# A change to a kernel

A Trainium2 kernel in raw Bass. Each change is traced through the code before it is run; then its result is given, and at the end why.

## The inputs

From the reference program:

~~~python
D_MODEL = 1024
BATCH = 1
SEQ = 512
DEPTH = 2
GRID_W = 64
CTX_LEN = 256
EPS = 1e-6
ROPE_BASE = 10000.0
Q_BLOCK = 128
NEG_INF = -1e30
A_HEADS = 4
A_NOPE = 128
A_ROPE = 64
A_V = 128
A_Q_RANK = 256
A_KV_RANK = 128
B_HEADS = 8
B_KV_HEADS = 2
B_HD = 64
WINDOW = 128
C_HEADS = 4
C_DK = 64
C_DV = 128
C_DECAY_RANK = 16
C_DECAY_TEMP = 16.0
C_CHUNK = 64
D_HEADS = 4
D_KV_HEADS = 2
D_HD = 128
N_BRANCH = 4
BRANCH_W = 512
D_FF = 4 * D_MODEL
A_COLS = A_Q_RANK + A_KV_RANK + A_ROPE
B_COLS = (B_HEADS + 2 * B_KV_HEADS) * B_HD
C_COLS = 2 * C_HEADS * C_DK + 2 * C_HEADS * C_DV + 2 * C_DECAY_RANK
D_COLS = (D_HEADS + 2 * D_KV_HEADS) * D_HD
GATE_COLS = N_BRANCH * D_MODEL
IN_SPLITS = (A_COLS, B_COLS, C_COLS, D_COLS, GATE_COLS)
IN_COLS = A_COLS + B_COLS + C_COLS + D_COLS + GATE_COLS
kernel_name = 'hybrid_parallel_mixer_flow_block'
_drawn_inputs = setup_inputs
def setup_inputs(seed: int = 0) -> dict:
    key = jax.random.key(seed)
    ks = jax.random.split(key, 24)
    f32 = jnp.float32
    L, D = DEPTH, D_MODEL
    def nrm(k, shape, scale):
        return jax.random.normal(k, shape, f32) * scale
    def gain(k, shape):
        return 1.0 + 0.05 * jax.random.normal(k, shape, f32)
    return {
        'x': nrm(ks[0], (BATCH, SEQ, D), 1.0),
        'c': nrm(ks[1], (BATCH, D), 1.0),
        'ctx': nrm(ks[2], (BATCH, CTX_LEN, D), 1.0),
        'c_ctx': nrm(ks[3], (D,), 1.0),
        'ada_w': nrm(ks[4], (L, D, 6 * D), 0.5 * D ** -0.5),
        'ada_b': nrm(ks[5], (L, 6 * D), 0.01),
        'norm1_w': gain(ks[6], (L, D)),
        'norm2_w': gain(ks[7], (L, D)),
        'w_in': nrm(ks[8], (L, D, IN_COLS), D ** -0.5),
        'mla_q_norm_w': gain(ks[9], (L, A_Q_RANK)),
        'mla_w_uq': nrm(ks[10], (L, A_Q_RANK, A_HEADS * (A_NOPE + A_ROPE)), A_Q_RANK ** -0.5),
        'mla_kv_norm_w': gain(ks[11], (L, A_KV_RANK)),
        'mla_w_ukv': nrm(ks[12], (L, A_KV_RANK, A_HEADS * (A_NOPE + A_V)), A_KV_RANK ** -0.5),
        'swa_sink': nrm(ks[13], (L, B_HEADS), 1.0),
        'gla_w_decay': nrm(ks[14], (L, 2, C_DECAY_RANK, C_HEADS * C_DK), C_DECAY_RANK ** -0.5),
        'gla_b_decay': nrm(ks[15], (L, 2, C_HEADS * C_DK), 0.01),
        'gla_norm_w': gain(ks[16], (L, C_DV)),
        'gqa_q_norm_w': gain(ks[17], (L, D_HD)),
        'gqa_k_norm_w': gain(ks[18], (L, D_HD)),
        'w_branch': nrm(ks[19], (L, N_BRANCH, BRANCH_W, D), BRANCH_W ** -0.5),
        'w_o': nrm(ks[20], (L, D, D), D ** -0.5),
        'mlp_w1': nrm(ks[21], (L, D, D_FF), D ** -0.5),
        'mlp_w2': nrm(ks[22], (L, D_FF, D), D_FF ** -0.5),
        'final_norm_w': gain(ks[23], (D,)),
    }
def setup_inputs(seed=0):
    import zlib
    import numpy as np
    out = dict(_drawn_inputs(seed))
    spreads = {}
    factors = {'norm1_w': 3.5,
     'mla_q_norm_w': 8.0,
     'mla_kv_norm_w': 8.0,
     'swa_sink': 64.0,
     'gla_b_decay': 8.0,
     'gla_norm_w': 7.152,
     'gqa_q_norm_w': 8.0,
     'gqa_k_norm_w': 8.0}
    for name, (base, spread) in spreads.items():
        noise = np.random.default_rng([zlib.crc32(name.encode()), seed]).standard_normal(out[name].shape)
        drawn = base * np.exp(spread * noise) if base else spread * noise
        out[name] = __import__('jax').numpy.asarray(drawn.astype(out[name].dtype))
    for name, factor in factors.items():
        out[name] = (out[name] * factor).astype(out[name].dtype)
    return out
~~~

## The kernel

This version passes the check below. Parts that the changes do not touch are left out, as marked.

~~~python
import numpy as np
import concourse.bass as bass
from concourse import mybir
from contextlib import ExitStack, contextmanager
P = 128
D_MODEL, SEQ, CTX, DEPTH, GRID_W = 1024, 512, 256, 2, 64
T = SEQ + CTX
KT = D_MODEL // P
NB, LB = T // P, SEQ // P
EPS, ROPE_BASE, NEG_INF = 1e-6, 10000.0, -1e30
A_HEADS, A_NOPE, A_ROPE, A_V, A_Q_RANK, A_KV_RANK = 4, 128, 64, 128, 256, 128
B_HEADS, B_KV, B_HD, WINDOW = 8, 2, 64, 128
# ... lines 13 to 15 left out
N_BRANCH, BRANCH_W, D_FF = 4, 512, 4096
BK = BRANCH_W // P
FF_GROUPS = D_FF // D_MODEL
LEVELS = (64, 32, 16, 8, 4, 2, 1)
# ... lines 20 to 28 left out
BRANCHES = "CABD"
BRANCH_INDEX = {"A": 0, "B": 1, "C": 2, "D": 3}
ADA_TILES = 6 * D_MODEL // P
ADA_FIRST = 2 * KT
ADA_PER_GROUP = ADA_TILES // (D_FF // D_MODEL)
N_GATE = N_BRANCH * KT
MOD_SHIFT1, MOD_SCALE1, MOD_GATE1, MOD_SHIFT2, MOD_SCALE2, MOD_GATE2 = (KT * n for n in range(6))
PROJ = {
    "C": [("r", h) for h in range(4)] + [("misc", 0), ("q", 0), ("q", 1), ("k", 0), ("k", 1)] + [("v", h) for h in range(4)],
    "A": [("cq", 0), ("cq", 1), ("ckv", 0)],
    "B": [("q", j) for j in range(4)] + [("k", 0), ("v", 0)],
    "D": [("q", j) for j in range(4)] + [("k", 0), ("k", 1), ("v", 0), ("v", 1)],
# ... lines 41 to 48 stand in the diff
    COL[_name] = N_COLS
    N_COLS += _n
class Signal:
    def __init__(self, sem, unit=1, half=False, credit=0):
        self.sem, self.unit, self.half, self.credit = sem, unit, half, credit
class Counts:
    def __init__(self, eng):
        self.eng, self.turn, self.jobs, self.rates, self.taken, self.body = eng, None, 0, {}, {}, {}
    def per_turn(self, sig):
        return self.rates.get(sig, self.jobs // 2 if sig.half else self.jobs)
    def next(self, sig, n=1):
        if self.turn is None:
            self.taken[sig] = self.taken.get(sig, 0) + n
            return self.taken[sig] * sig.unit + sig.credit
        self.body[sig] = self.body.get(sig, 0) + n
        first = (self.taken.get(sig, 0) + self.body[sig]) * sig.unit + sig.credit
        return self.turn * (self.per_turn(sig) * sig.unit) + first
# ... lines 66 to 74 left out
    def loop(self, turns, jobs, rates={}):
# ... lines 76 to 88 left out
    def next(self, slot, sig):
        free = self.last(slot)
        self.declared[sig] = self.declared.get(sig, 0) + 1
        self.held[slot] = (sig.sem, self.declared[sig] + sig.credit)
        return free
    def job_before_last(self, counts, x, sig):
        before = self.declared.get(sig, 0) + sig.credit - 1 + x
# ... lines 96 to 98 left out
        for k, slot in enumerate(last_two):
            self.held[slot] = (sig.sem, self.declared[sig] + sig.credit - 1 + k)
def build(nc, w_ada, w8, w_gate, w_merge, xT, cvec, cols_d, small_d, wdec_d, tabs_d, const_d, glamask_d, winmask_d, out):
# ... lines 102 to 104 left out
    with ctx:
# ... lines 106 to 112 left out
        def rows(name, first, n, dt=f32):
            return at(name, [n, T], dt, first * ROW)
        R_X, R_H, R_M, R_Y, R_S = 0, KT, 3 * KT, 4 * KT, 5 * KT
        X = rows("X", R_X, KT)
        Hh, Hl = rows("Hh", R_H, KT, f32r), rows("Hl", R_H + KT, KT, f32r)
# ... lines 118 to 137 left out
        raw, wh, wl = [], [], []
# ... lines 139 to 143 left out
        ada_g_raw = [at(f"ada_g_raw{k}", [KT, P], f32, offset + k * D_MODEL * 4) for k in range(2)]
        offset += 2 * D_MODEL * 4
        mod_g_t = [at(f"mod_g_t{k}", [P], f32, offset + k * P * 4) for k in range(2)]
        offset += 2 * P * 4
        logits_out = at("logits_out", [T], f32, offset)
# ... lines 149 to 158 left out
        ident, sel = ident_all[:, 0:P], ident_all[:, P:P + 2]
# ... lines 160 to 163 left out
        mod = const("mod", [ADA_TILES, 2])
# ... lines 165 to 173 left out
        slot = [ctx.enter_context(nc.psum_tensor(f"slot{k}", [P, 1024], f32)) for k in range(4)]
        unit_at, values_at = [slot[2][:, 0:SEQ], slot[2][:, SEQ:2 * SEQ]], slot[3][:, 0:SEQ]
        level_at = [slot[2][:, 0:SEQ], slot[2][:, SEQ:2 * SEQ]]
# ... lines 177 to 182 stand in the diff
            return Signal(ctx.enter_context(nc.semaphore(name)), **kw)
# ... lines 184 to 188 left out
        ada_g_full = [sig(f"ada_g_full{k}", unit=16) for k in range(2)]
        ada_read = sig("ada_read")
        high_done, low_done = sig("high_done"), sig("low_done")
        job_done = sig("job_done")
        logits_copied, logits_saved = sig("logits_copied"), sig("logits_saved", unit=16)
        logits_back = [sig(f"logits_back{k}", unit=16) for k in range(2)]
        part_done, ada_g_copied, column_ready, column_read = sig("part_done"), sig("ada_g_copied"), sig("column_ready"), sig("column_read")
# ... lines 196 to 228 left out
        def col(layer, name, k=0):
# ... lines 230 to 253 left out
            return C_HEADS if branch == "C" else sum(t["last"] for t in attention_tiles(branch, layer))
# ... lines 255 to 260 left out
            return [(x, min(x + 3, n)) for x in range(0, n, 3)]
# ... lines 262 to 268 stand in the diff
                cut = end if layer else min(end - 1, first + (2 * (end - first) + 2) // 3)
                for part, a, b in ((0, first, cut), (1, cut, end)):
                    for h in range(a, b):
                        steps[h].append((j, part, (h - a) * KT // (b - a), (h - a + 1) * KT // (b - a)))
# ... lines 273 to 278 stand in the diff
        EARLY_COPIES = sum(kind != "r" for kind, _ in PROJ["C"][:EARLY])
# ... lines 280 to 309 left out
        def output_parts(branch, tile, dst):
            if branch == "B":
                g, n = tile["g"], tile["n"]
# ... lines 313 to 323 stand in the diff
            def tile(src, dst, full, p, size):
                sp.dma_start(dst[p][:, 0:size, :], src).then_inc(full[p].sem, 16)
            for dst, src in ((cv[:, :], cvec), (cols[:, :, :], cols_d), (ident_all[:, :], const_d)):
                sp.dma_start(dst, src).then_inc(consts_in.sem, 16)
            for k in range(2):
                half = slice(k * KT // 2, (k + 1) * KT // 2)
                sp.dma_start(X[:, half, :], xT[:, half, :]).then_inc(x_first[k].sem, 16)
            for c in range(FIRST_PIECES):
# ... lines 332 to 338 stand in the diff
                    sp.wait_ge(low_done.sem, jobs - 1)
                tile(src, raw, raw_full, jobs % 2, size)
                jobs += 1
            def ada_tile(layer, g):
                if layer:
# ... lines 344 to 389 stand in the diff
            for k in range(KT):
                sp.wait_ge(out_ready.sem, k + 1)
                sp.dma_start(out[:, k, :], M[:, k, 0:SEQ]).then_inc(out_saved.sem, 16)
            sp.wait_ge(out_saved.sem, 16 * KT)
        @block.gpsimd
        def _(pool):
            w = Counts(pool)
            def modulation_tiles(first):
                with pool.Fori(0, ADA_TILES // 2) as turn:
                    for k in range(2):
                        pool.wait_ge(ada_read.sem, turn * 2 + (first + k - 1))
                        pool.dma_start(ada_raw[k][:, :, :], w_ada[turn * 2 + (first + k)]).then_inc(ada_full[k].sem, 16)
            def tables(b, layer):
                if b == "C":
                    pool.dma_start(tab[64:64 + 2 * C_RANK, 0:C_HEADS * P], wdec_d[layer]).then_inc(tab_in.sem, 16)
                else:
                    pool.dma_start(tab[:, :], tabs_d[1 if b == "D" else 0]).then_inc(tab_in.sem, 16)
# ... lines 407 to 420 left out
                        pool.wait_ge(copied.sem, w.next(copied, COPIES["C"] + (OTHER_COPIES if layer else 0)))
# ... lines 422 to 441 left out
        def _(pe):
            w, slots = Counts(pe), Slots(init_done)
            jobs = [0]
            parts_done = [0]
            def mm(dst, lhsT, rhs, start=True, stop=True):
                return pe.matmul(dst, lhsT, rhs, start=start, stop=stop)
            def split_product(dst, w_high, w_low, x_high, x_low, n, kts, per_k=None, w_at=0):
                for lo, hi in chunks(n):
                    for k in range(kts):
                        if per_k is not None and lo == 0:
                            pe.wait_ge(per_k.sem, w.next(per_k))
                        for a, (wp, xp) in enumerate(((w_high, x_high), (w_high, x_low), (w_low, x_high))):
                            last = mm(dst[:, lo:hi], wp[:, w_at + k, :], xp[:, k, lo:hi],
                                      start=k == 0 and a == 0, stop=k == kts - 1 and a == 2)
                return last
# ... lines 457 to 501 left out
            def modulation_in(dst, full, tile):
                pe.wait_ge(full.sem, w.next(full))
                for k in range(KT):
                    strip = slice(32 * (k % 4), 32 * (k % 4 + 1))
                    last = mm(dst[strip, :], cs_wide[:, k, :], tile[:, k, :], start=k < 4, stop=k >= 4)
                last.then_inc(ada_read.sem, 1)
# ... lines 508 to 524 left out
            def later_gate(layer, g, part, first_k, end_k):
                p = jobs[0] % 2
                if first_k == 0:
                    if part == 0:
                        pe.wait_ge(low_done.sem, w.next(low_done))
                    if parts_done[0] > 0:
                        pe.wait_ge(logits_copied.sem, parts_done[0])
                    if part == 0 and layer == 0 and g > 0:
                        pe.wait_ge(ada_g_copied.sem, g)
                        if g > 1:
                            pe.wait_ge(column_read.sem, g - 1)
                    if part == 1:
                        modulation_in(later_ada, ada_g_full[g % 2], ada_g_raw[g % 2])
                        if g > 0:
                            mm(later_cols, mod_g_t[(g - 1) % 2][:, :], sel)
                dst, lo, hi = (later[:, 0:SEQ], 0, SEQ) if part == 0 else (later[:, 0:CTX], SEQ, T)
                for k in range(first_k, end_k):
                    for a, (wp, xp) in enumerate(((wh[p], Hh), (wh[p], Hl), (wl[p], Hh))):
                        last = mm(dst, wp[:, k, :], xp[:, k, lo:hi], start=k == 0 and a == 0, stop=k == KT - 1 and a == 2)
                if end_k == KT:
                    parts_done[0] += 1
                    if part == last_part(layer):
                        last.then_inc(job_done.sem, 1)
# ... lines 548 to 553 stand in the diff
                    pe.wait_ge(ada_g_copied.sem, g)
                    pe.wait_ge(column_read.sem, g - 1)
            def last_column():
                mm(later_cols, mod_g_t[(N_GATE - 1) % 2][:, :], sel).then_inc(column_ready.sem, 1)
# ... lines 558 to 567 left out
            def rotate(where, src):
                pe.wait_ge(*slots.next(where, rot_read))
                mm(slot[where][:, 0:SEQ], rot_t, src[:, 0:SEQ]).then_inc(rot_done.sem, 1)
            def chain_rotate(bank, src, parts=P):
                pe.wait_ge(*slots.next(("rotated", bank), rot_read))
# ... lines 573 to 578 left out
            def project(branch, nq):
                plan = PROJ[branch]
                for n in range(len(plan) + 1):
# ... lines 582 to 596 left out
                    beside = 1 + 2 * ((n - 1) % 2)
# ... lines 598 to 605 left out
                        ones_sum(beside, SQ["D"][(n - 1) % 2], nq if kind == "q" else T, ln_read).then_inc(sum_done.sem, 1)
# ... lines 607 to 609 left out
                            ones_sum(1, SQ["A"][j], nq, ln_read, j == 0, j == 1).then_inc(sum_done.sem, 1)
                        else:
                            ones_sum(3, SQ["A"][0], T, ln_read).then_inc(sum_done.sem, 1)
# ... lines 613 to 615 left out
            def branch_c(layer, nq):
                nc_q = nq // P
                pe.wait_ge(copied.sem, w.next(copied, COPIES["C"] - EARLY_COPIES))
                chain_begins()
                steps = later_steps("C", layer, C_HEADS * (len(LEVELS) + 1))
                def output(h):
# ... lines 622 to 631 left out
                    for lo, hi in chunks(nq):
                        last = mm(slot[0][:, lo:hi], ones[:, :], kit[:, lo:hi])
                    last.then_inc(sum_done.sem, 1)
# ... lines 635 to 640 stand in the diff
                        if n == len(LEVELS) and h + 1 < C_HEADS:
# ... lines 642 to 647 left out
                            left, right = ks[buffer], qs[buffer]
# ... lines 649 to 655 stand in the diff
                            pe.wait_ge(q_ready.sem, w.next(q_ready))
                        for c in range(LB):
                            s = slice(c * P, (c + 1) * P)
# ... lines 659 to 665 stand in the diff
                                last = mm(level_ctx_at[where][:, d], left[:, s], right[:, s])
                        last.then_inc(lvl_done.sem, 1)
                        if n == 0:
                            pe.wait_ge(*slots.next("c1", state_ready))
                            pe.wait_ge(kt_copied.sem, w.next(kt_copied))
                            for c in range(NB):
                                s = slice(c * P, (c + 1) * P)
# ... lines 673 to 678 stand in the diff
                pe.wait_ge(small_in.sem, w.next(small_in))
# ... lines 680 to 705 left out
                pe.wait_ge(copied.sem, w.next(copied, COPIES["A"]))
# ... lines 707 to 710 left out
            def attention(branch, layer):
# ... lines 712 to 716 left out
                for i in range(len(tiles) + LAG + 1):
                    if i < len(tiles):
# ... lines 719 to 735 left out
                        else:
                            h = tile["h"]
                            for lo, hi in ((0, SEQ), (SEQ, T)):
                                if hi <= a:
                                    continue
                                if branch == "A":
                                    part = slice((h % 2) * A_ROPE, (h % 2 + 1) * A_ROPE)
                                    mm(out_s[:, lo:hi], QY[:, h, qs_], KN[h][:, lo:hi], start=True, stop=False)
                                    last = mm(out_s[:, lo:hi], QR[part, h // 2, qs_], KR[part, lo:hi], start=False, stop=True)
                                else:
# ... lines 746 to 752 stand in the diff
                        values_in = 0
                        pe.wait_ge(*slots.next("values", y_low))
                        for x, m in enumerate(tile["keys"]):
# ... lines 756 to 766 left out
                    if LAG <= i < len(tiles) + LAG:
# ... lines 768 to 770 left out
                        for lo, hi in key_units(tile):
# ... lines 772 to 775 left out
                            units += 1
# ... lines 777 to 783 stand in the diff
                for x in range(KT):
                    p = jobs[0] % 2
                    pe.wait_ge(low_done.sem, w.next(low_done))
                    pe.wait_ge(*slots.next(2 * p, z_read))
                    split_product(slot[2 * p], wh[p], wl[p], Yh, Yl, nq, BK).then_inc(job_done.sem, 1)
# ... lines 789 to 818 left out
            for layer in range(DEPTH):
# ... lines 820 to 825 left out
                for b in BRANCHES:
# ... lines 827 to 835 left out
                    if b in "BD":
                        pe.wait_ge(copied.sem, w.next(copied, COPIES[b]))
                        pe.wait_ge(roped.sem, w.next(roped, sum(kind != "v" for kind, _ in PROJ[b])))
# ... lines 839 to 846 left out
        def _(act):
            w = Counts(act)
            jobs = [0]
            kept = [0]
            def done(ins):
                ins.then_inc(act_own.sem, 1)
# ... lines 853 to 859 stand in the diff
                act.activation(tmp[:, k % 2, 0:n], X[:, k, 0:n], ACT.Square).then_inc(x_squared.sem, 1)
            def begin_job(square_before=None):
                n = jobs[0] % N_JOBS
# ... lines 863 to 867 left out
                act.wait_ge(job_done.sem, w.next(job_done))
# ... lines 869 to 878 left out
            def later_out(layer, part):
                if part == last_part(layer):
                    act.wait_ge(job_done.sem, w.next(job_done))
                    jobs[0] += 1
                else:
                    act.wait_ge(part_done.sem, w.next(part_done))
                if part == 0 and kept[0] > 0:
                    act.wait_ge(logits_saved.sem, 16 * kept[0])
                dst, src = (logits_out[:, 0:SEQ], later[:, 0:SEQ]) if part == 0 else (logits_out[:, SEQ:T], later[:, 0:CTX])
# ... lines 888 to 898 stand in the diff
                    high(n, n % 2)
            def norm(n, gain, shift_at, first=False):
# ... lines 901 to 922 left out
            def project(branch, layer, nq):
# ... lines 924 to 942 left out
                        act.activation(SQ["A"][n % 2][:, 0:nn], s[:, 0:nn], ACT.Square).then_inc(squared.sem, 1)
# ... lines 944 to 947 left out
                        act.activation(SQ["D"][n % 2][:, 0:nn], s[:, 0:nn], ACT.Square).then_inc(squared.sem, 1)
# ... lines 949 to 951 left out
                for n in range(len(plan) + 1):
# ... lines 953 to 962 left out
                    beside = 1 + 2 * ((n - 1) % 2)
                    if kind == "v":
                        act.wait_ge(tr_done.sem, w.next(tr_done))
                        dst = VB[:, :, :].rearrange("p a t -> p (a t)") if branch == "B" else V[:, j, :]
                        act.activation(dst, slot[beside][:, 0:T], ACT.Copy).then_inc(copied.sem, 1)
# ... lines 968 to 976 left out
            def branch_c(layer, nq):
                f, b = slice(0, C_DK), slice(C_DK, P)
                hooks = len(LEVELS) + 1
                ends = later_ends("C", layer, C_HEADS * hooks)
# ... lines 981 to 987 stand in the diff
                    act.activation(kit[:, 0:nq], slot[1][:, 0:nq], ACT.Square).then_inc(squared.sem, 1)
                    rsqrt(slot[0], nq, C_DV, kit)
                def output_high(h):
                    act.wait_ge(y_full.sem, w.next(y_full))
                    act.activation(Yh[:, h, 0:nq], QY[:, h, 0:nq], ACT.Copy).then_inc(y_high.sem, 1)
# ... lines 993 to 996 left out
                for h in range(C_HEADS):
# ... lines 998 to 1003 stand in the diff
                    act.activation(ee[1][f, 0:T], diff[0][f, 0:T], ACT.Exp, scale=1.0 / C_TEMP)
                    act.activation(ee[1][b, 0:T], cumy[b, 0:T], ACT.Exp, scale=1.0 / C_TEMP)
# ... lines 1006 to 1011 stand in the diff
# ... lines 1012 to 1020 left out
                        if n == 0:
                            act.wait_ge(kt_done.sem, w.next(kt_done))
                            act.activation(kit, slot[0][:, 0:T], ACT.Copy).then_inc(kt_copied.sem, 1)
                        if n == 1:
                            act.wait_ge(lvl_done.sem, w.next(lvl_done))
                            ins = act.activation(acc[:, 0:SEQ], level_at[0], ACT.Copy)
                            if nq == T:
# ... lines 1028 to 1040 stand in the diff
                    act.wait_ge(proj_done.sem, w.next(proj_done))
                    act.activation(QY[:, h, 0:nq] if kind == "n" else QR[:, h, 0:nq], slot[2 * (n % 2)][:, 0:nq], ACT.Copy).then_inc(copied.sem, 1)
                act.wait_ge(normed.sem, w.next(normed, 3))
                for h in range(A_HEADS):
                    act.wait_ge(proj_done.sem, w.next(proj_done))
                    act.activation(KN[h], slot[2 * (h % 2)][:, 0:T], ACT.Copy).then_inc(copied.sem, 1)
                va = VA[:, :, :].rearrange("p a t -> p (a t)")
                for n in range(NB):
                    act.wait_ge(proj_done.sem, w.next(proj_done))
                    act.activation(va[:, n * SEQ:(n + 1) * SEQ], slot[2 * (n % 2)][:, 0:SEQ], ACT.Copy).then_inc(copied.sem, 1)
            def attention(branch, layer):
# ... lines 1052 to 1055 left out
                for i in range(len(tiles) + LAG + 2):
                    if i - 1 > LAG and tiles[i - LAG - 2]["last"]:
# ... lines 1058 to 1061 left out
                    if LAG < i <= len(tiles) + LAG:
                        tile = tiles[i - LAG - 1]
                        for lo, hi in key_units(tile):
                            act.wait_ge(prob_t.sem, w.next(prob_t))
                            act.activation(PT[branch][:, lo:hi, tile["col"]:tile["col"] + P],
                                           unit_bank(units)[:, 0:(hi - lo) * P].rearrange("p (b s) -> p b s", s=P), ACT.Copy).then_inc(pt_ready.sem, 1)
# ... lines 1068 to 1071 left out
                    if i < len(tiles):
# ... lines 1073 to 1076 left out
                        if branch == "B":
                            head = tile["g"] * B_GROUP + tile["j"]
                            act.activation(sink_e[:, s:s + 1], col(layer, "sink", head), ACT.Exp, bias=negmax[:, s:s + 1])
# ... lines 1080 to 1086 stand in the diff
                    n = jobs[0] % N_JOBS
# ... lines 1088 to 1093 left out
                    act.wait_ge(job_done.sem, w.next(job_done))
# ... lines 1095 to 1099 left out
            def mlp(nq):
                def group(n, final, first=False):
                    def hidden_high(p, j):
                        act.wait_ge(ff_read.sem, w.next(ff_read))
                        act.activation(Uh[:, j, 0:nq], tmp[:, 2 + p, 0:nq], ACT.Copy).then_inc(u_high.sem, 1)
# ... lines 1105 to 1134 left out
            for layer in range(DEPTH):
# ... lines 1136 to 1156 left out
                for k in range(KT):
                    act.activation(Mh[:, k, 0:nq], M[:, k, 0:nq], ACT.Copy).then_inc(m_high.sem, 1)
# ... lines 1159 to 1166 left out
        def _(dve):
# ... lines 1168 to 1171 left out
                dve.wait_ge(dve_own.sem, w.next(dve_own))
# ... lines 1173 to 1179 stand in the diff
                low(n + 1)
            def later_out(layer, part):
                if part != last_part(layer):
                    return
                dve.wait_ge(job_done.sem, w.next(job_done))
                jobs[0] += 1
            def later_low(more):
                if more:
                    low((jobs[0] + 1) % N_JOBS)
            def last_column():
                dve.wait_ge(column_ready.sem, w.next(column_ready))
                dve.tensor_copy(mod[:, ADA_FIRST + N_GATE - 1, :], later_cols).then_inc(column_read.sem, 1)
                dve.wait_ge(column_read.sem, w.next(column_read, N_GATE))
# ... lines 1193 to 1302 left out
            def branch_c(layer, nq):
                f, b = slice(0, C_DK), slice(C_DK, P)
                dve.wait_ge(copied.sem, w.next(copied, COPIES["C"] + (OTHER_COPIES if layer else 0)))
                dve.wait_ge(r_read.sem, w.next(r_read, 4))
                hooks = len(LEVELS) + 1
                ends = later_ends("C", layer, C_HEADS * hooks)
                later_begins()
                def gates_out(h, n):
                    for j, part in ends[h * hooks + n]:
                        later_out(layer, part)
                def gates_low(h, n):
                    if n < 0:
# ... lines 1315 to 1321 stand in the diff
                    dve.tensor_tensor(kit[:, 0:nq], slot[1][:, 0:nq], kit[:, 0:nq], ALU.mult).then_inc(oc_read.sem, 1)
# ... lines 1323 to 1329 left out
                for h in range(C_HEADS):
# ... lines 1331 to 1338 left out
                    def overlay(n):
# ... lines 1340 to 1346 left out
                        ins = dve.copy_predicated(acc[:, 0:SEQ].rearrange("p (b s) -> p b s", s=P), mask.to_broadcast([P, LB, P]),
                                                  level_at[n % 2].rearrange("p (b s) -> p b s", s=P))
                        if nq == T:
# ... lines 1350 to 1355 stand in the diff
                    dve.wait_ge(inter_e.sem, w.next(inter_e))
                    dve.tensor_tensor(qi[:, 0:nq], qq[:, h, 0:nq], ee[0][:, 0:nq], ALU.mult)
# ... lines 1358 to 1363 stand in the diff
                    def state_step(step):
                        for part, order in orders:
                            src, dst = order[step], order[step + 1]
                            if step == 0:
                                ins = dve.tensor_copy(state[part, dst, :], ds[part, src, :])
                            else:
                                ins = dve.scalar_tensor_tensor(out=state[part, dst, :], in0=state[part, src, :], scalar=dec[part, src:src + 1],
# ... lines 1371 to 1378 stand in the diff
                            gates_out(h, n - 1)
# ... lines 1380 to 1406 left out
                    gates_low(h, hooks - 2)
                    dve.wait_ge(lvl_read.sem, w.next(lvl_read))
# ... lines 1409 to 1414 stand in the diff
                    dve.scalar_tensor_tensor(out=XS[:, k, 0:nq], in0=XS[:, k, 0:nq], scalar=col(layer, "a_q", k), in1=RSTD["A"][0][:, 0:nq],
# ... lines 1416 to 1427 left out
            def attention(branch, layer):
# ... lines 1429 to 1431 left out
                for i in range(len(tiles) + LAG + 2):
# ... lines 1433 to 1447 left out
                    if 1 <= i <= len(tiles):
# ... lines 1449 to 1452 left out
                        if branch == "B":
                            done(dve.tensor_tensor(sums[:, s:s + 1], sums[:, s:s + 1], sink_e[:, s:s + 1], ALU.add))
                        done(dve.reciprocal(recip[:, s:s + 1], sums[:, s:s + 1]))
# ... lines 1456 to 1462 stand in the diff
                            ins = dve.tensor_tensor(lo_, ps, hi_.bitcast(f32), ALU.subtract)
                        ins.then_inc(y_low.sem, 1)
            def modulation_columns(first, n):
                dve.wait_ge(mod_done.sem, w.next(mod_done))
                dve.tensor_copy(mod[:, first:first + n, :], slot[3][:, 0:2 * n].rearrange("p (a s) -> p a s", s=2)).then_inc(mod_read.sem, 1)
# ... lines 1468 to 1609 left out
def kernel(x, c, ctx, c_ctx, ada_w, ada_b, norm1_w, norm2_w, w_in, mla_q_norm_w, mla_w_uq, mla_kv_norm_w, mla_w_ukv,
# ... lines 1611 to 1621 left out
    ada, w8, w_gate, w_merge, cols, small, wdec = [], [], [], [], [], [], []
# ... lines 1623 to 1675 left out
~~~

## The check

Each version is built for the chip and then run in the instruction-level simulator with its race detector on. The run must end, and the outputs must be finite and agree with the reference within bounds. A version can fail by a data race, a semaphore race, a deadlock, NaN or inf, wrong values, a read of memory that it has not written, or a refusal by the build. The simulator fills memory that was never written with NaN and refuses most reads of bytes that still belong to an earlier tile.

## Change 1, to the kernel above

~~~diff
--- before.py
+++ after.py
@@ -41,8 +41,10 @@
 }
 FIRST_PIECES = KT // 2
 N_PROJ = {b: len(PROJ[b]) for b in BRANCHES}
-LATER_GATES = {"C": 12, "A": 8, "B": 8, "D": 4}
-FIRST_GATE = {b: sum(LATER_GATES[a] for a in BRANCHES[:n]) for n, b in enumerate(BRANCHES)}
+LEVEL_GATES, WHOLE_GATES = 12, (1, 2)
+LATER_GATES = ({"C": LEVEL_GATES + 5 * WHOLE_GATES[0], "A": 3, "B": 8, "D": 4},
+               {"C": LEVEL_GATES + 5 * WHOLE_GATES[1], "A": 2, "B": 5, "D": 3})
+FIRST_GATE = [{b: sum(n_gates[a] for a in BRANCHES[:n]) for n, b in enumerate(BRANCHES)} for n_gates in LATER_GATES]
 COL, N_COLS = {}, 0
 for _name, _n in (("ada_b", ADA_TILES), ("norm1", KT), ("norm2", KT), ("final", KT), ("a_q", 2), ("a_kv", 1),
                   ("c_norm", 1), ("d_q", 1), ("d_k", 1), ("c_bias", C_HEADS), ("sink", B_HEADS)):
@@ -177,6 +179,7 @@
         level_ctx_at = [slot[3][:, 0:CTX], slot[3][:, CTX:2 * CTX]]
         later = slot[3][:, SEQ:2 * SEQ]
         later_ada, later_cols = later[:, CTX:CTX + P], later[:, CTX + P:CTX + P + 2]
+        beside = slot[3][:, 0:SEQ]
         g_kept = nc.dram_tensor("g_kept", [N_GATE, P, T], f32, kind="Internal").ap()
         x_kept = nc.dram_tensor("x_kept", [P, KT, T], f32, kind="Internal").ap()
         def sig(name, **kw):
@@ -262,7 +265,7 @@
         def unit_bank(u):
             return unit_at[u % 2]
         def later_steps(branch, layer, hooks):
-            n = LATER_GATES[branch]
+            n = LEVEL_GATES if branch == "C" else LATER_GATES[layer][branch]
             steps = [[] for _ in range(hooks)]
             for j in range(n):
                 first, end = j * hooks // n, (j + 1) * hooks // n
@@ -273,6 +276,8 @@
             return steps
         def later_ends(branch, layer, hooks):
             return [[(j, part) for j, part, _, end in step if end == KT] for step in later_steps(branch, layer, hooks)]
+        def level_gate(layer, h, j):
+            return WHOLE_GATES[layer] * (h + 1) + j
         def last_part(layer):
             return 0 if layer else 1
         EARLY = next(n for n, (kind, j) in enumerate(PROJ["C"]) if kind == "v")
@@ -313,11 +318,12 @@
                 src = values_at[0:B_HD, 0:tile["width"]].rearrange("p (a o s) -> p o a s", o=2, s=P)
                 return [(dst[odd * B_HD:(odd + 1) * B_HD, 2 * g:2 * g + 2, n * P:(n + 1) * P], src[:, odd, :, :]) for odd in range(2)]
             return [(dst[:, tile["h"], tile["q0"]:tile["q0"] + tile["width"]], values_at[:, 0:tile["width"]])]
-        SIZES = []
-        for b in BRANCHES:
-            SIZES += [KT] * (N_PROJ[b] + LATER_GATES[b]) + [BK] * KT
-        SIZES += [KT] * (KT + 2 * FF_GROUPS * KT)
-        N_JOBS = len(SIZES)
+        SIZES = [[], []]
+        for sizes, n_gates in zip(SIZES, LATER_GATES):
+            for b in BRANCHES:
+                sizes += [KT] * (N_PROJ[b] + n_gates[b]) + [BK] * KT
+            sizes += [KT] * (KT + 2 * FF_GROUPS * KT)
+        N_JOBS = len(SIZES[0])
         ADA_STEPS = [x for x in range(2 * KT) if x % 4 < 3]
         @block.sync
         def _(sp):
@@ -332,7 +338,7 @@
                 for a in range(2):
                     src = w_ada[a * KT + 2 * c:a * KT + 2 * c + 2].rearrange("t p k n -> p t k n")
                     sp.dma_start(ada_first[c][:, 2 * a:2 * a + 2, :, :], src).then_inc(ada_first_full[c].sem, 16)
-            jobs = at8 = gates = merges = kept = outs = 0
+            jobs = at8 = merges = kept = outs = 0
             def weights(src, size):
                 nonlocal jobs
                 if jobs >= 2:
@@ -344,46 +350,46 @@
                     return
                 sp.wait_ge(ada_read.sem, ADA_FIRST + g - 1)
                 sp.dma_start(ada_g_raw[g % 2][:, :, :], w_ada[ADA_FIRST + g]).then_inc(ada_g_full[g % 2].sem, 16)
-            def keep_logits(layer, g):
+            def keep_logits(layer, end):
+                nonlocal kept
                 nq = queries(layer)
-                sp.wait_ge(logits_copied.sem, N_GATE + g + N_GATE + 1 if layer else 2 * g + 2)
-                sp.dma_start(g_kept[g][:, 0:nq], logits_out[:, 0:nq]).then_inc(logits_saved.sem, 16)
+                while kept < end:
+                    sp.wait_ge(logits_copied.sem, 2 * N_GATE + kept + 1 if layer else 2 * kept + 2)
+                    sp.dma_start(g_kept[kept][:, 0:nq], logits_out[:, 0:nq]).then_inc(logits_saved.sem, 16)
+                    kept += 1
             def bring_logits(layer, g, x):
                 nq = queries(layer)
                 if x == 0:
                     sp.wait_ge(y_low.sem, outs)
-                    sp.wait_ge(logits_saved.sem, 16 * (layer * N_GATE + g + KT))
+                sp.wait_ge(logits_saved.sem, 16 * (layer * N_GATE + g + x + 1))
                 if x >= 2:
                     sp.wait_ge(gate_ready.sem, merges - 1)
                 sp.dma_start(logits_in[x % 2][:, 0:nq], g_kept[g + x][:, 0:nq]).then_inc(logits_back[x % 2].sem, 16)
             for layer in range(DEPTH):
-                gates = 0
+                gate_jobs, kept = [], 0
                 for b in BRANCHES:
                     outs += outputs(b, layer)
                     for k in range(N_PROJ[b]):
+                        keep_logits(layer, sum(j <= jobs - 4 for j in gate_jobs))
                         weights(w8[at8], KT)
                         at8 += 1
-                    n = LATER_GATES[b]
-                    for j in range(n):
-                        if j >= 4:
-                            keep_logits(layer, gates + j - 4)
-                        weights(w_gate[layer * N_GATE + gates + j], KT)
+                    for j in range(LATER_GATES[layer][b]):
+                        keep_logits(layer, sum(j <= jobs - 4 for j in gate_jobs))
+                        gate_jobs.append(jobs)
+                        weights(w_gate[layer * N_GATE + len(gate_jobs) - 1], KT)
                         if j > 0:
-                            ada_tile(layer, gates + j - 1)
+                            ada_tile(layer, len(gate_jobs) - 2)
+                    first = BRANCHES.index(b) * KT
                     for x in range(KT + 1):
-                        if x < 2 and n >= 4 - x:
-                            keep_logits(layer, gates + n - 4 + x)
+                        keep_logits(layer, sum(j <= jobs - 4 for j in gate_jobs))
                         if x < KT:
-                            weights(w_merge[layer * N_GATE + BRANCHES.index(b) * KT + x], BK)
+                            weights(w_merge[layer * N_GATE + first + x], BK)
                         if x == 0:
-                            ada_tile(layer, gates + n - 1)
-                        if x == 1:
-                            keep_logits(layer, gates + n - 2)
-                            keep_logits(layer, gates + n - 1)
+                            ada_tile(layer, len(gate_jobs) - 1)
                         if x >= 1:
-                            bring_logits(layer, BRANCHES.index(b) * KT, x - 1)
+                            keep_logits(layer, len(gate_jobs))
+                            bring_logits(layer, first, x - 1)
                             merges += 1
-                    gates += n
                 for k in range(KT + 2 * FF_GROUPS * KT):
                     weights(w8[at8], KT)
                     at8 += 1
@@ -548,6 +554,26 @@
                         jobs[0] += 1
                     else:
                         last.then_inc(part_done.sem, 1)
+            def whole_gates(layer, first_g):
+                pe.wait_ge(logits_copied.sem, parts_done[0])
+                for i in range(WHOLE_GATES[layer]):
+                    g, p = first_g + i, jobs[0] % 2
+                    pe.wait_ge(low_done.sem, w.next(low_done))
+                    last = split_product(level_at[i], wh[p], wl[p], Hh, Hl, SEQ, KT)
+                    if layer == 0:
+                        if g > 0:
+                            pe.wait_ge(ada_g_copied.sem, g)
+                            if g > 1:
+                                pe.wait_ge(column_read.sem, g - 1)
+                        modulation_in(beside[:, CTX:CTX + P], ada_g_full[g % 2], ada_g_raw[g % 2])
+                        if g > 0:
+                            mm(beside[:, CTX + P:CTX + P + 2], mod_g_t[(g - 1) % 2][:, :], sel)
+                        for k in range(KT):
+                            for a, (wp, xp) in enumerate(((wh[p], Hh), (wh[p], Hl), (wl[p], Hh))):
+                                last = mm(beside[:, 0:CTX], wp[:, k, :], xp[:, k, SEQ:T], start=k == 0 and a == 0, stop=k == KT - 1 and a == 2)
+                    last.then_inc(job_done.sem, 1)
+                    jobs[0] += 1
+                    parts_done[0] += 1 + last_part(layer)
             def later_over(layer, g):
                 pe.wait_ge(logits_copied.sem, parts_done[0])
                 if layer == 0:
@@ -635,6 +661,7 @@
                 for h in range(C_HEADS):
                     if h > 0:
                         output(h - 1)
+                    whole_gates(layer, level_gate(layer, h, 3 * h) - WHOLE_GATES[layer])
                     pe.wait_ge(inter_qk.sem, w.next(inter_qk))
                     transposes("c0", slot[0], ki, NB, kt_copied).then_inc(kt_done.sem, 1)
                     for n in range(len(LEVELS) + 1):
@@ -649,7 +676,9 @@
                         more = steps[h * (len(LEVELS) + 1) + n]
                         if nq == SEQ:
                             for step in more:
-                                later_gate(layer, FIRST_GATE["C"] + step[0], *step[1:])
+                                later_gate(layer, level_gate(layer, h, step[0]), *step[1:])
+                        if n == 0:
+                            pe.wait_ge(logits_copied.sem, parts_done[0])
                         pe.wait_ge(*slots.next(("level", where), acc_first if n == 0 else lvl_read))
                         if n != 1:
                             pe.wait_ge(k_ready.sem, w.next(k_ready))
@@ -659,7 +688,7 @@
                             last = mm(level_at[where][:, s], left[:, s], right[:, s])
                         if nq == T:
                             for step in more:
-                                later_gate(layer, FIRST_GATE["C"] + step[0], *step[1:])
+                                later_gate(layer, level_gate(layer, h, step[0]), *step[1:])
                             pe.wait_ge(*slots.last(("level", 1 - where)))
                             for c in range(LB, NB):
                                 s, d = slice(c * P, (c + 1) * P), slice((c - LB) * P, (c - LB + 1) * P)
@@ -673,6 +702,7 @@
                                 last = mm(slot[1][:, s], kit[:, s], V[:, h, s])
                             last.then_inc(ds_done.sem, 1)
                 output(C_HEADS - 1)
+                whole_gates(layer, LATER_GATES[layer]["C"] - WHOLE_GATES[layer])
                 slots.declared[y_low] = slots.declared.get(y_low, 0) + C_HEADS
                 chain_over(("c0", "c1", ("level", 0), ("level", 1)))
             def branch_a(nq):
@@ -746,7 +776,7 @@
                                     last = mm(out_s[:, lo:hi], QY[:, h, qs_], KD[:, h // (D_HEADS // D_KV), lo:hi])
                         last.then_inc(scores_done.sem, 1)
                         for step in steps[i]:
-                            later_gate(layer, FIRST_GATE[branch] + step[0], *step[1:])
+                            later_gate(layer, FIRST_GATE[layer][branch] + step[0], *step[1:])
                     if i > LAG and tiles[i - LAG - 1]["last"]:
                         tile = tiles[i - LAG - 1]
                         pe.wait_ge(pt_ready.sem, w.next(pt_ready, values_in))
@@ -777,7 +807,7 @@
                             values_in += 1
                 chain_over(("c0", "c1", ("unit", 0), ("unit", 1), "values"))
             def merge(branch, layer, nq, groups):
-                later_over(layer, FIRST_GATE[branch] + LATER_GATES[branch])
+                later_over(layer, FIRST_GATE[layer][branch] + LATER_GATES[layer][branch])
                 pe.wait_ge(y_low.sem, w.next(y_low, groups))
                 if layer == 0 and branch == BRANCHES[-1]:
                     last_column()
@@ -853,7 +883,8 @@
                 act.wait_ge(act_own.sem, w.next(act_own))
             def high(n, p):
                 act.wait_ge(raw_full[p].sem, w.next(raw_full[p]))
-                act.activation(wh[p][:, 0:SIZES[n], :], raw[p][:, 0:SIZES[n], :], ACT.Copy).then_inc(high_done.sem, 1)
+                size = SIZES[jobs[0] // N_JOBS][n]
+                act.activation(wh[p][:, 0:size, :], raw[p][:, 0:size, :], ACT.Copy).then_inc(high_done.sem, 1)
             def square(k, n):
                 if k == 2 or k >= 4:
                     act.wait_ge(part_summed.sem, w.next(part_summed))
@@ -888,11 +919,24 @@
                 act.activation(dst, src, ACT.Copy).then_inc(logits_copied.sem, 1)
                 if part == last_part(layer):
                     if layer == 0:
-                        g = kept[0]
-                        act.activation(mod_g_t[g % 2][:, :], later_ada, ACT.Copy).then_inc(ada_g_copied.sem, 1)
-                        if g > 0:
-                            act.activation(mod[:, ADA_FIRST + g - 1, :], later_cols, ACT.Copy).then_inc(column_read.sem, 1)
+                        later_ada_out(later)
                     kept[0] += 1
+            def later_ada_out(bank):
+                g = kept[0]
+                act.activation(mod_g_t[g % 2][:, :], bank[:, CTX:CTX + P], ACT.Copy).then_inc(ada_g_copied.sem, 1)
+                if g > 0:
+                    act.activation(mod[:, ADA_FIRST + g - 1, :], bank[:, CTX + P:CTX + P + 2], ACT.Copy).then_inc(column_read.sem, 1)
+            def whole_out(layer, i, more):
+                act.wait_ge(job_done.sem, w.next(job_done))
+                jobs[0] += 1
+                if kept[0] > 0:
+                    act.wait_ge(logits_saved.sem, 16 * kept[0])
+                act.activation(logits_out[:, 0:SEQ], level_at[i], ACT.Copy).then_inc(logits_copied.sem, 1)
+                if layer == 0:
+                    act.activation(logits_out[:, SEQ:T], beside[:, 0:CTX], ACT.Copy).then_inc(logits_copied.sem, 1)
+                    later_ada_out(beside)
+                kept[0] += 1
+                later_high(more)
             def later_high(more):
                 if more:
                     n = (jobs[0] + 1) % N_JOBS
@@ -981,7 +1025,7 @@
                 def gates_out(h, n):
                     for j, part in ends[h * hooks + n]:
                         later_out(layer, part)
-                        later_high(part == last_part(layer) and j + 1 < LATER_GATES["C"])
+                        later_high(part == last_part(layer))
                 later_begins()
                 def norm_factors():
                     act.wait_ge(oc_done.sem, w.next(oc_done))
@@ -998,6 +1042,8 @@
                     if h > 0:
                         norm_factors()
                         levels_over()
+                    for i in range(WHOLE_GATES[layer] - 1):
+                        whole_out(layer, i, True)
                     act.wait_ge(diff_ready.sem, w.next(diff_ready))
                     act.activation(ee[0][f, 0:T], cumy[f, 0:T], ACT.Exp, scale=1.0 / C_TEMP)
                     act.activation(ee[0][b, 0:T], diff[0][b, 0:T], ACT.Exp, scale=1.0 / C_TEMP)
@@ -1006,6 +1052,7 @@
                     act.activation(dec[:, :], tot[:, :], ACT.Exp, scale=1.0 / C_TEMP).then_inc(inter_e.sem, 1)
                     if h > 0:
                         output_high(h - 1)
+                    whole_out(layer, WHOLE_GATES[layer] - 1, True)
                     for n, m in enumerate(LEVELS):
                         if n == 0:
                             act.wait_ge(inter_qk.sem, w.next(inter_qk))
@@ -1028,13 +1075,15 @@
                                 ins = act.activation(acc[:, SEQ:T], level_ctx_at[0], ACT.Copy)
                             ins.then_inc(acc_first.sem, 1)
                     gates_out(h, hooks - 3)
+                    gates_out(h, hooks - 2)
                     if h + 1 < C_HEADS:
                         decays(layer, h + 1)
-                    gates_out(h, hooks - 2)
                     gates_out(h, hooks - 1)
                 norm_factors()
                 levels_over()
                 output_high(C_HEADS - 1)
+                for i in range(WHOLE_GATES[layer]):
+                    whole_out(layer, i, i + 1 < WHOLE_GATES[layer])
             def branch_a(nq):
                 order = [("n", h) for h in range(A_HEADS)] + [("rope", j) for j in range(2)]
                 for n, (kind, h) in enumerate(order):
@@ -1080,7 +1129,7 @@
                         act.activation(PB[branch][i % (LAG + 1)][:, 0:b - a], slot[i % 2][:, a:b], ACT.Exp, bias=negmax[:, s:s + 1],
                                        scale=SCALE[branch], accum_out=sums[:, s:s + 1]).then_inc(exp_ready.sem, 1)
                     for j, part in over:
-                        later_high(part == last_part(layer) and j + 1 < LATER_GATES[branch])
+                        later_high(part == last_part(layer) and j + 1 < LATER_GATES[layer][branch])
             def merge(branch, nq):
                 act.preload_act_table(ACT.Sigmoid)
                 for x in range(KT):
@@ -1173,7 +1222,8 @@
             def low(n, p=None):
                 p = n % 2
                 dve.wait_ge(high_done.sem, w.next(high_done))
-                dve.tensor_tensor(wl[p][:, 0:SIZES[n], :], raw[p][:, 0:SIZES[n], :], wh[p][:, 0:SIZES[n], :].bitcast(f32),
+                size = SIZES[jobs[0] // N_JOBS][n]
+                dve.tensor_tensor(wl[p][:, 0:size, :], raw[p][:, 0:size, :], wh[p][:, 0:size, :].bitcast(f32),
                                   ALU.subtract).then_inc(low_done.sem, 1)
             def later_begins():
                 n = jobs[0] % N_JOBS
@@ -1315,7 +1365,10 @@
                         h, n = h - 1, n + hooks
                     if h >= 0:
                         for j, part in ends[h * hooks + n]:
-                            later_low(part == last_part(layer) and j + 1 < LATER_GATES["C"])
+                            later_low(part == last_part(layer))
+                def whole_out(more=True):
+                    later_out(layer, last_part(layer))
+                    later_low(more)
                 def readout(h):
                     dve.wait_ge(oc_done.sem, w.next(oc_done))
                     dve.wait_ge(rstd_ready.sem, w.next(rstd_ready))
@@ -1350,6 +1403,7 @@
                             ins = dve.copy_predicated(acc[:, SEQ:T].rearrange("p (b s) -> p b s", s=P), mask.to_broadcast([P, NB - LB, P]),
                                                       level_ctx_at[n % 2].rearrange("p (b s) -> p b s", s=P))
                         ins.then_inc(lvl_read.sem, 1)
+                    gates_low(h, -1)
                     difference(0)
                     if h > 0:
                         readout(h - 1)
@@ -1358,6 +1412,8 @@
                     dve.tensor_tensor(ki, kk[:, h, :], ee[1], ALU.mult).then_inc(inter_qk.sem, 1)
                     if h > 0:
                         output_low(h - 1)
+                    for i in range(WHOLE_GATES[layer] - 1):
+                        whole_out()
                     ds = slot[1][:, 0:T].rearrange("p (b s) -> p b s", s=P)
                     orders = ((f, [LB + c for c in range(NB - LB)] + list(range(LB))),
                               (b, [NB - 1 - c for c in range(NB)]))
@@ -1371,8 +1427,8 @@
                                                                in1=ds[part, src, :], op0=ALU.mult, op1=ALU.add)
                         return ins
                     for n, m in enumerate(LEVELS):
-                        if n == 0:
-                            gates_low(h, -1)
+                        if n == 1:
+                            whole_out()
                         if n >= 3:
                             gates_low(h, n - 3)
                         if n >= 2:
@@ -1409,6 +1465,8 @@
                 gates_low(C_HEADS, -1)
                 readout(C_HEADS - 1)
                 output_low(C_HEADS - 1)
+                for i in range(WHOLE_GATES[layer]):
+                    whole_out(i + 1 < WHOLE_GATES[layer])
             def branch_a(layer, nq):
                 dve.wait_ge(rstd_ready.sem, w.next(rstd_ready))
                 for k in range(2):
@@ -1456,7 +1514,7 @@
                         pb = PB[branch][(i - 1) % (LAG + 1)][:, 0:b - a]
                         dve.tensor_scalar(pb, pb, recip[:, s:s + 1], None, ALU.mult).then_inc(prob_ready.sem, 1)
                     for j, part in over:
-                        later_low(part == last_part(layer) and j + 1 < LATER_GATES[branch])
+                        later_low(part == last_part(layer) and j + 1 < LATER_GATES[layer][branch])
                     if i - 1 > LAG and tiles[i - LAG - 2]["last"]:
                         dve.wait_ge(y_high.sem, w.next(y_high))
                         for (lo_, ps), (hi_, _) in zip(output_parts(branch, tiles[i - LAG - 2], Yl), output_parts(branch, tiles[i - LAG - 2], Yh)):
~~~

### Trace

1. The hunks, in order.
- Tables: `LATER_GATES` and `FIRST_GATE` become per layer, with `LEVEL_GATES` and `WHOLE_GATES`.
- `beside = slot[3][:, 0:SEQ]` names a PSUM bank.
- `later_steps` and `level_gate`: gate numbering.
- `SIZES` becomes two lists.
- SP: `keep_logits` now catches up to `end`; `bring_logits` waits on `logits_saved` for each x; the job loop changes.
- PE: `whole_gates` writes `level_at[i]` (slot[2]) and `beside`. It is called before each head and once at the end. A `logits_copied` wait is added at n == 0.
- Act: sizes, `later_ada_out`, `whole_out`, and `gates_out(h, hooks - 2)` moved before `decays`.
- DVE: sizes, `whole_out`, and `gates_low(h, -1)` moved earlier.

2. Counts. Layer 0 is 12+5=17, then 3, 8, 4: 32. Layer 1 is 12+10=22, then 2, 5, 3: 32. Both equal N_GATE, so both `SIZES` lists have one length and `N_JOBS` serves both. At the layer wrap entry 0 is KT in both lists. Sizes agree.

3. Gate numbers. With 32 hooks and 12 gates, the bounds are 0, 2, 5, 8, so three level gates fit each head. Whole gates of head h start at W*(h+1)+3h-W = W*h+3h. Layer 1: head 0 has 0,1, its level gates are 2..4, and head 1 starts at 5. The final call starts at 22-2=20, and the last level gate is 8+11=19. Layer 0: the final gate is 16, after 4+11=15. The numbering is gapless.

4. Could a step range be empty and make `first_k == 0` true twice, doubling the `low_done` wait? That needs more than KT=8 hooks in one part. In C the longest span is 3. If A has one hook per head and 128-query block, it has 24/3=8 in layer 0 (part 0 gets 6) and 16/2=8 in layer 1: exactly one k per hook. B has 6 and at most 7, D 6 and at most 6. `attention_tiles` is left out, so this rests on that tile count. On it, no part doubles.

5. `logits_copied` counts. A whole gate adds `1 + last_part(layer)`: 2 in layer 0, 1 in layer 1. Act's `whole_out` increments twice and once respectively. SP waits `2 * kept + 2`, then `2 * N_GATE + kept + 1`: 64+1 for the first of layer 1. They match.

6. SP saves. Is a save too late for Act's `logits_saved` wait? For gate job g, Act needs g-1 saved. SP saves g-1 before `weights(g+3)`, hence after `weights(g+2)`, which waits `low_done >= g+1`, the low of job g. PE needs that low anyway. For the last gate, x == 1 runs `keep_logits(layer, len(gate_jobs))` in sequence. Only one save is in flight, because copy k+1 follows `logits_saved >= 16*kept`; no shared-semaphore ambiguity of the kind the Trainium skill's DMA page warns about. `bring_logits` needs 8, 16, 24, 32 saves; C, A, B and D have supplied 17, 20, 28, 32 and 22, 24, 29, 32. Closed.

7. The ada tile. `ada_tile(g)` goes out after the next job's weights and waits `ADA_FIRST + g - 1`, so gates through g-2 have been read. `modulation_in` of whole gate g then finds its tile. `mod_g_t[(g-1)%2]` is guarded by `ada_g_copied >= g`; `column_read >= g-1` matches Act's one increment per gate after the first. Rewriting `mod_g_t[g%2]` follows the `job_done` of a gate that comes after its last use.

8. PSUM in `beside`. The order is strips, then columns, then the CTX accumulation, all in one bank. As the Trainium skill's PSUM page states, `first_mm` clears bits and not data over bank and quadrant. The strips finish accumulating before the column matmul clears bits, and the CTX group starts last and is not interrupted. The SEQ product lies in slot[2], another bank. Shapes are 256+128+2 of 512 columns: legal.

9. Who reads `level_at` before the whole gates overwrite it? Level 7 of head h-1 is read by DVE into `acc`, closing with `lvl_read`. PE runs `output(h - 1)` first, which ends in a sum over the squares of the output made from the finished `acc`. The wait lines inside are left out, but a product of `acc` has to follow the last overlay. For head 0, `copied` has covered the projection copies and `chain_begins` precedes.

10. Who reads the whole gate before level 0 overwrites it? The new `pe.wait_ge(logits_copied.sem, parts_done[0])` at n == 0. Does it in layer 1 also demand a level gate that ended at hook 0? The first level gate ends at hook 1, so `parts_done` covers none of this head's level gates. In layer 0 the steps come after the level. In layer 1, whole gates 0 and 1 use separate banks, so Act may read one while PE writes the other. After the final whole gates, `merge` begins with `later_over`, which waits `logits_copied` before slot[2] is reused.

11. Deadlock trace, layer 1, head h, first whole job G. low(G) comes after the out of G-2 (hook 4). high(G+1) is in Act's `gates_out(h-1, hooks-1)`, low(G+1) in the moved `gates_low(h, -1)`, before `difference(0)`. PE can therefore finish G and G+1 without anything from the new head but its `decays` and `decay_sums`. Act: `norm_factors`, `levels_over`, out of G, high(G+2), `diff_ready` (DVE already issued it), exps, `output_high`, out of G+1 (save of G follows `weights(G+3)`, which needs low(G+1)), high(G+3). DVE: `readout`, `inter_e`, `inter_qk`, `output_low`, out of G and low(G+2), then at n == 1 out of G+1 and low(G+3). PE after `inter_qk` takes level gate G+2 with low(G+2). No cycle.

12. Layer 0, W=1: `range(0)` skips the early calls. low(G+1) is ready from `gates_low(h, -1)`; low(G+2) is made at n == 1, and PE wants it at hook 2. The level work needed meanwhile does not wait for it. In the last call `more` is false only on the last gate, so highs and lows number one per out as before.

13. Moved `gates_out(h, hooks - 2)`: in layer 0 it waits the part-0 `part_done` of hook 6, which PE issues at n = 6, before the n = 7 block. `decays` is then served at n = 7 before the hook-7 gate finishes. No inversion. Act's copies before `gates_out(h, hooks-1)` free the `later` bank for hook 7.

14. Names. PE's and Act's `project` assign a local `beside` integer; `whole_gates` and `whole_out` are other functions and see the PSUM slice. `later_ada_out(later)` slices the same columns as `later_ada` and `later_cols`. `kept` is nonlocal on SP and initialised.

15. Weighing: no fault stands. The riskiest access is the whole-gate write into `level_at` and `beside` around the level scratch, closed by `output(h - 1)` ahead of it and behind it by the n == 0 `logits_copied` wait, for `beside` together with the `ada_g_copied` and `column_read` waits of `later_gate`. What remains uncertain is the left-out waits in `output` and `chain_begins`. The forecast is a pass.

Verdict before the run: it passes the check (chance of passing: 80 in 100).

### Result

The version passed the check. It also gave the right result on a Trainium2 chip.

## Why change 1 passed

A near version deadlocked:

~~~text
DeadlockException: Deadlock detected!
simulate(): machine quiescent with 21 timeline(s) still parked — deadlock:
  core 0 I-1299: parked on SemWait { wait: SyncWait { sync_type: semaphore, id: 170, ant_name: Some("y_low"), wait_mode: sem_ge_imm, wait_value: Some(12), wait_reg: None }, receive_overhead_ns: 8 }
  core 0 I-17475: parked on SemWait { wait: SyncWait { sync_type: semaphore, id: 118, ant_name: Some("logits_saved"), wait_mode: sem_ge_imm, wait_value: Some(304), wait_reg: None }, receive_overhead_ns: 8 }
[cut]
~~~

From that version to this one:

~~~diff
--- before.py
+++ after.py
@@ -388,5 +388,5 @@
                             ada_tile(layer, len(gate_jobs) - 1)
                         if x >= 1:
-                            keep_logits(layer, first + x)
+                            keep_logits(layer, len(gate_jobs))
                             bring_logits(layer, first, x - 1)
                             merges += 1
~~~

The place most easily broken is the end of branch A in layer 0, where saving the last gates meets the wait for A's outputs. C has 17 gates and A 3, so A owns gates 17, 18 and 19. At merge x == 1 the job index is the last gate's plus 2, so `sum(j <= jobs - 4 for j in gate_jobs)` reaches gate 17: 18 saves.

The near version then called `keep_logits(layer, first + x)`, that is 8 + 1 = 9, which saves nothing, and `bring_logits` went to `sp.wait_ge(y_low.sem, outs)`. The message shows a wait for `y_low` 12, the same count as in this wait: 4 outputs of C plus 8 of A. It also shows `logits_saved` 304 = 16 * 19, likely the Activation engine's `16 * kept[0]` before it copies gate 19. That needs gate 18 saved, which the sync queue would do only after the wait. A's remaining outputs need that engine's later work, so the cycle closes.

`keep_logits(layer, len(gate_jobs))` raises the target to 20, so gates 18 and 19 are saved before the `y_low` wait. In C the short target was harmless: `output_low(C_HEADS - 1)` precedes the final `whole_out` calls. The deciding rule comes from the code: a save that the outputs depend on must be queued before the wait for those outputs.

The trace in hindsight. The forecast was right. Step 6 came closest: it cites `keep_logits(layer, len(gate_jobs))` at x == 1, but does not test it against the `y_low` wait that follows in `bring_logits`, or against the Activation engine inside attention. The cycle traces in steps 11 and 12 cover only branch C, so the place where the near version stopped was not closed.

Step 4 is false in "exactly one k per hook" for layer 0: A's part 0 spreads 8 k over 6 hooks and part 1 spreads 8 over 2, four each. Only layer 1 has one each. Its conclusion that no part doubles stands.

Step 4's tile counts, step 9's waits inside `output` and step 13's serving of `decays` rest on left-out lines; the pass settles these doubts for the simulated run.

To carry over. When an in-order DMA queue's saving schedule is rewritten, check at each branch's end that every save the compute engines need to finish that branch is queued before the wait for its outputs, using the new gate totals per branch.
